# Retiming of the gated-recurrence stages within the projection loop's slot timetable

A Trainium2 kernel in Tile, reviewed for correctness before it was run.

## The reference

~~~python
import math
import jax, jax.numpy as jnp
from jax import lax
import numpy as np
D_MODEL = 1024
BATCH = 1
SEQ = 1024
DEPTH = 1
GRID_W = 64
N_HEADS_A = 8
HEAD_DIM = 64
W_ATTN = N_HEADS_A * HEAD_DIM
WIN_H = 8
WIN_W = 16
N_BLOCKS_B = 8
BLOCK_W = 64
W_LRU = N_BLOCKS_B * BLOCK_W
CONV_W = 4
C_LRU = 8.0
SPLITS = (W_ATTN, W_ATTN, W_ATTN, W_ATTN, W_LRU, W_LRU, D_MODEL, D_MODEL)
D_IN = sum(SPLITS)
ALPHA = (2 * DEPTH) ** 0.25
BETA = (8 * DEPTH) ** -0.25
LN_EPS = 1e-5
kernel_name = "hybrid_natten_rglru_deepnorm_encoder"
def layer_norm(x, g, b):
    xf = x.astype(jnp.float32)
    mu = jnp.mean(xf, axis=-1, keepdims=True)
    var = jnp.mean(jnp.square(xf - mu), axis=-1, keepdims=True)
    y = (xf - mu) * lax.rsqrt(var + LN_EPS)
    return (y * g.astype(jnp.float32) + b.astype(jnp.float32)).astype(x.dtype)
def neighbourhood_attention(q, k, v, rpb):
    B, S, H, Dh = q.shape
    rows = S // GRID_W
    kh = min(WIN_H, rows)
    r = jnp.arange(rows)
    c = jnp.arange(GRID_W)
    rs = jnp.clip(r - kh // 2, 0, rows - kh)
    cs = jnp.clip(c - WIN_W // 2, 0, GRID_W - WIN_W)
    key_r = rs[:, None] + jnp.arange(kh)[None, :]
    key_c = cs[:, None] + jnp.arange(WIN_W)[None, :]
    dr = key_r - r[:, None] + (WIN_H - 1)
    dc = key_c - c[:, None] + (WIN_W - 1)
    n_keys = kh * WIN_W
    scale = Dh ** -0.5
    q_rows = (q * scale).reshape(B, rows, GRID_W, H, Dh).transpose(1, 0, 2, 3, 4)
    def row_fn(args):
        q_row, kr, drr = args
        idx = (kr[None, :, None] * GRID_W + key_c[:, None, :]).reshape(GRID_W, n_keys)
        k_g = k[:, idx]
        v_g = v[:, idx]
        bias = rpb[:, drr[:, None, None], dc[None, :, :]]
        bias = bias.transpose(0, 2, 1, 3).reshape(H, GRID_W, n_keys).astype(jnp.float32)
        s = jnp.einsum('bqhd,bqnhd->bhqn', q_row, k_g).astype(jnp.float32) + bias[None]
        p = jax.nn.softmax(s, axis=-1).astype(v.dtype)
        return jnp.einsum('bhqn,bqnhd->bqhd', p, v_g)
    o = lax.map(row_fn, (q_rows, key_r, dr))
    return o.transpose(1, 0, 2, 3, 4).reshape(B, S, H * Dh)
def centred_depthwise_conv(u, w, b):
    S = u.shape[1]
    left = CONV_W // 2
    up = jnp.pad(u, ((0, 0), (left, CONV_W - 1 - left), (0, 0)))
    out = sum(up[:, j:j + S] * w[j] for j in range(CONV_W))
    return out + b
def _lin_combine(e1, e2):
    a1, b1 = e1
    a2, b2 = e2
    return a1 * a2, a2 * b1 + b2
def rg_lru(x, w_gate, b_gate, lam, reverse):
    B, S, W = x.shape
    xb = x.reshape(B, S, N_BLOCKS_B, BLOCK_W)
    g = jnp.einsum('bsnd,gnde->gbsne', xb, w_gate) + b_gate[:, None, None]
    g = jax.nn.sigmoid(g.astype(jnp.float32)).reshape(2, B, S, W)
    r_gate, i_gate = g[0], g[1]
    log_a = -C_LRU * jax.nn.softplus(-lam.astype(jnp.float32)) * r_gate
    a = jnp.exp(log_a)
    mult = jnp.sqrt(-jnp.expm1(2.0 * log_a))
    first = S - 1 if reverse else 0
    pos = jnp.arange(S)[None, :, None]
    mult = jnp.where(pos == first, 1.0, mult)
    bx = mult * i_gate * x.astype(jnp.float32)
    _, h = lax.associative_scan(_lin_combine, (a, bx), axis=1, reverse=reverse)
    return h.astype(x.dtype)
def hybrid_layer(x, w_in, rpb, conv_w, conv_b, gate_w, gate_b, lam, w_ba, w_bb, b_merge, w_out, ln_g, ln_b):
    B, S, D = x.shape
    proj = x @ w_in
    offs = list(np.cumsum(SPLITS)[:-1])
    q, k, v, z_a, u, z_b, g_a, g_b = jnp.split(proj, offs, axis=-1)
    hs = (B, S, N_HEADS_A, HEAD_DIM)
    attn = neighbourhood_attention(q.reshape(hs), k.reshape(hs), v.reshape(hs), rpb)
    y_a = attn * jax.nn.silu(z_a)
    u = centred_depthwise_conv(u, conv_w, conv_b)
    h = rg_lru(u, gate_w[0], gate_b[0], lam[0], False) + rg_lru(u, gate_w[1], gate_b[1], lam[1], True)
    y_b = h * jax.nn.silu(z_b)
    m = jax.nn.sigmoid(g_a + b_merge[0]) * (y_a @ w_ba) + jax.nn.sigmoid(g_b + b_merge[1]) * (y_b @ w_bb)
    out = m @ w_out
    return layer_norm(ALPHA * x + out, ln_g, ln_b)
def setup_inputs(seed: int = 0) -> dict:
    key = jax.random.key(seed)
    ks = jax.random.split(key, 16)
    f32 = jnp.float32
    D = D_MODEL
    x = jax.random.normal(ks[0], (BATCH, SEQ, D), f32)
    emb_ln_g = 1.0 + 0.01 * jax.random.normal(ks[1], (D,), f32)
    emb_ln_b = 0.01 * jax.random.normal(ks[2], (D,), f32)
    w_in = jax.random.normal(ks[3], (DEPTH, D, D_IN), f32) * D ** -0.5
    rpb = 0.1 * jax.random.normal(ks[4], (DEPTH, N_HEADS_A, 2 * WIN_H - 1, 2 * WIN_W - 1), f32)
    conv_w = jax.random.normal(ks[5], (DEPTH, CONV_W, W_LRU), f32) * CONV_W ** -0.5
    conv_b = 0.01 * jax.random.normal(ks[6], (DEPTH, W_LRU), f32)
    lru_gate_w = jax.random.normal(ks[7], (DEPTH, 2, 2, N_BLOCKS_B, BLOCK_W, BLOCK_W), f32) * BLOCK_W ** -0.5
    lru_gate_b = 0.01 * jax.random.normal(ks[8], (DEPTH, 2, 2, N_BLOCKS_B, BLOCK_W), f32)
    a_c = jax.random.uniform(ks[9], (DEPTH, 2, W_LRU), f32, 0.9, 0.999)
    a_base = a_c ** (1.0 / C_LRU)
    lru_lambda = jnp.log(a_base) - jnp.log1p(-a_base)
    w_branch_attn = jax.random.normal(ks[10], (DEPTH, W_ATTN, D), f32) * (W_ATTN ** -0.5) * BETA
    w_branch_lru = jax.random.normal(ks[11], (DEPTH, W_LRU, D), f32) * (W_LRU ** -0.5) * BETA
    b_merge = 0.01 * jax.random.normal(ks[12], (DEPTH, 2, D), f32)
    w_out = jax.random.normal(ks[13], (DEPTH, D, D), f32) * (D ** -0.5) * BETA
    ln_g = 1.0 + 0.01 * jax.random.normal(ks[14], (DEPTH, D), f32)
    ln_b = 0.01 * jax.random.normal(ks[15], (DEPTH, D), f32)
    return {"x": x, "emb_ln_g": emb_ln_g, "emb_ln_b": emb_ln_b, "w_in": w_in, "rpb": rpb,
            "conv_w": conv_w, "conv_b": conv_b, "lru_gate_w": lru_gate_w, "lru_gate_b": lru_gate_b,
            "lru_lambda": lru_lambda, "w_branch_attn": w_branch_attn, "w_branch_lru": w_branch_lru,
            "b_merge": b_merge, "w_out": w_out, "ln_g": ln_g, "ln_b": ln_b}
def reference(x, emb_ln_g, emb_ln_b, w_in, rpb, conv_w, conv_b, lru_gate_w, lru_gate_b, lru_lambda,
              w_branch_attn, w_branch_lru, b_merge, w_out, ln_g, ln_b):
    h = layer_norm(x, emb_ln_g, emb_ln_b)
    for l in range(DEPTH):
        h = hybrid_layer(h, w_in[l], rpb[l], conv_w[l], conv_b[l], lru_gate_w[l], lru_gate_b[l],
                         lru_lambda[l], w_branch_attn[l], w_branch_lru[l], b_merge[l], w_out[l],
                         ln_g[l], ln_b[l])
    return h
_drawn_inputs = setup_inputs
def setup_inputs(seed=0):
    import zlib
    import numpy as np
    out = dict(_drawn_inputs(seed))
    spreads = {}
    factors = {'emb_ln_g': 5.257,
     'emb_ln_b': 4.091,
     'rpb': 8.0,
     'conv_b': 5.943,
     'lru_gate_b': 64.0,
     'w_branch_attn': 3.997,
     'b_merge': 35.963,
     'ln_g': 33.115,
     'ln_b': 32.956}
    for name, (base, spread) in spreads.items():
        noise = np.random.default_rng([zlib.crc32(name.encode()), seed]).standard_normal(out[name].shape)
        drawn = base * np.exp(spread * noise) if base else spread * noise
        out[name] = __import__('jax').numpy.asarray(drawn.astype(out[name].dtype))
    for name, factor in factors.items():
        out[name] = (out[name] * factor).astype(out[name].dtype)
    return out
~~~

## The kernel before

This version passed the check below.

Parts that the change does not touch are left out, as marked.

~~~python
import itertools
import math
from contextlib import ExitStack
import concourse.bass as bass
import concourse.tile as tile
from concourse import mybir
from concourse._compat import with_exitstack
from concourse.masks import make_identity
F32 = mybir.dt.float32
F32R = mybir.dt.float32r
AF = mybir.ActivationFunctionType
ALU = mybir.AluOpType
P = 128
S = 1024
D = 1024
NK = D // P
H = 8
DH = 64
GR, GC = 16, 64
NT = S // P
HALF = 512
ALPHA = 2.0 ** 0.25
EPS = 1e-5
TWICE = 4.0
C_LRU = 8.0
N_PAIR = 17
WARM = 18, 4, 0
CONV_AT = (14, 31, 52, 73)
GATE_AT = (21, 31, 42, 52, 63, 73, 84, 94)
LATE_AT = (109, 109, 110, 111, 112)
HEAD_AT = 116
TOKENS_AT = ((1, 4, (4, 4, 5, 5)), (2, 5, (6, 6, 7, 7)), (3, 7, (8, 8, 9, 9)), (9, 11, (12, 12, 13, 13)))
RATES_AT = 14
LO_POOL = ("a11", "a22")
HI_POOL = ("a12", "s2", "s1", "s3", "s4")
FIRST_POOL = ("a22", "s4")
HI_ACT = (1, 2, 3, 16)
HELD = (18, 32, 37, 39, 60, 81)
U_PAIRS = (1, 6)
BLOCKS = (1, 0, 6, 4, 3, 2, 5, 7)
SCORES = (0, 1, 2, 5, 6, 7, 3, 4)
PV_LAG = 3
FILL = (16, 20, 20, 20, 20, 20, 20, 20, 12)
BIAS_W = 7 * P
SM_CW, SM_CB, SM_GB, SM_LAM, SM_BM, SM_LN, SM_N = 0, 16, 20, 36, 44, 60, 76
HALVES = ((slice(0, 64), slice(64, P)), (slice(64, P), slice(0, 64)))
TILES = [(slice(0, GR), slice(8 * i, 8 * i + 8)) for i in range(NT)]
def near(t):
    return range(max(t - 1, 0), min(t + 2, NT))
def tiled(ap, n):
    return ap[:, n * HALF:(n + 1) * HALF].rearrange("p (j r c) -> p j r c", r=GR, c=8)
def gridded(ap, n):
    return ap.rearrange("p (r j c) -> p j r c", r=GR, c=8)[:, 4 * n:4 * n + 4]
@with_exitstack
def encoder_kernel(ctx, tc, x, xt, gb1, gb, w_qk, w_v, w_s, w_ba, w_bb, w_gate, smalls, bias, w_out, out):
    nc = tc.nc
    V, A, G, PE, SP = nc.vector, nc.scalar, nc.gpsimd, nc.tensor, nc.sync
    def pool(name, side="left", **kw):
        return tc.alloc_tile_pool(name=name, bufs=1, side=side, reuse_waits="tile", **kw)
    ps0 = tc.alloc_tile_pool(name="ps0", bufs=4, space=bass.MemoryType.PSUM, reuse_waits="tile")
    psg = tc.alloc_tile_pool(name="psg", bufs=1, space=bass.MemoryType.PSUM, reuse_waits="tile")
    banks = [ps0]
    dram = tc.alloc_tile_pool(name="dram", bufs=1, space=bass.MemoryType.DRAM)
    cst = pool("cst")
    hb = pool("hb")
    wsp = pool("wsp")
    hts = [pool(f"ht{c}") for c in (4, 3, 1, 2)]
    hb12 = pool("hb12", "right")
    turns = []
    places = itertools.chain((0, 1, 2, 3, 0, 1, 3, 0, 3, 2, 1, 3, 2, 0, 1), itertools.cycle((2, 3, 0, 1)))
    def bank(name):
        if turns:
            return banks[0].tile([P, HALF], F32, tag=next(turns[0]), bufs=2, name=name)
        if banks[0] is ps0:
            return ps0.tile([P, HALF], F32, tag=f"b{next(places)}", bufs=1, name=name)
        return banks[0].tile([P, HALF], F32, tag="bank", name=name)
    h_d = dram.tile([NT, P, D], F32, name="h_d")
    v_d = dram.tile([4, P, NT, 4 * DH], F32, name="v_d")
    q_d = dram.tile([H // 2, P, 2, S], F32, name="q_d")
    k_d = dram.tile([H // 2, P, 2, S], F32, name="k_d")
    rs_d = dram.tile([H, NT, P], F32, name="rs_d")
    za_d = dram.tile([4, P, S], F32, name="za_d")
    zb_d = dram.tile([4, P, S], F32, name="zb_d")
    yb_d = dram.tile([4, P, S], F32, name="yb_d")
    ga_d = dram.tile([NK, P, S], F32, name="ga_d")
    gb_d = dram.tile([NK, P, S], F32, name="gb_d")
    few = cst.tile([P, 8], F32, name="few")
    eps_t, eps_z, warm = (few[:, c:c + 1] for c in range(3))
    smh = cst.tile([P, 16], F32, name="smh")
    ident = cst.tile([P, P], F32, name="ident")
    make_identity(nc, ident[:])
    V.memset(eps_t, EPS)
    V.memset(eps_z, EPS * TWICE * TWICE)
    A.activation(warm, eps_t, AF.Sqrt)
    kept = cst.tile([P, 8], F32, name="kept")
    sp, nsp, t0, t1, t2 = (cst.tile([P, 8], F32, name=f"sp{c}") for c in range(5))
    sm = cst.tile([P, SM_N], F32, name="sm")
    def pair(pl, shape, name, **kw):
        return [pl.tile(shape, F32R, name=f"{name}_{c}", **({**kw, "tag": kw["tag"] + c} if "tag" in kw else kw))
                for c in "hl"]
    B11 = pair(hb, [P, 4, HALF], "b11")
    B21 = pair(hb, [P, 4, HALF], "b21")
    B22 = pair(hb, [P, 4, HALF], "b22")
    B12 = pair(hb12, [P, 4, HALF], "b12")
    blocks = [[B11, B12], [B21, B22]]
    def lo_of(eng, lo, full, hi):
        eng.tensor_tensor(lo, full, hi.bitcast(F32), ALU.subtract)
    def mm3(o, ops, quantum=None, first=True, last=True):
        prods = [p for (lh, ll), (rh, rl) in ops for p in ((lh, rh), (ll, rh), (lh, rl))]
        for i, (a, b) in enumerate(prods):
            PE.matmul(o, a, b, start=first and i == 0, stop=last and i == len(prods) - 1,
                      skip_group_check=not (first and last))
            if quantum and i % quantum == quantum - 1:
                yield
    def run(gen):
        for _ in gen:
            pass
    OPS = ("a11", "a12", "s2", "s1", "s3", "s4", "a22")
    INTO = dict(s2="a11", s3="a11", a22="a11", s4="s1")
    wpl = pool("wpl", "right")
    ln = pool("ln", "right")
    order = tc.manual_schedule(engines={V.engine, A.engine, G.engine, SP.engine})
    order.__enter__()
    v_tags = [f"w{o}{c}" for o in OPS for c in "hl"] + ["a11", "a22"]
    wv = [[wsp.tile([P, HALF], F32R, tag=t, bufs=2 if t == "a22" else 1, name=f"wv{c}{k}")
           for k, t in enumerate(v_tags[8 * c:8 * c + 8])] for c in range(2)]
    gb_t = [[wsp.tile([P, HALF], F32, tag=f"s{2 * z + c + 1}", name=f"gb{z}{c}") for c in range(2)] for z in range(2)]
    wvs = [hts[0].tile([P, 4, HALF], F32, tag="ht4" + c, name=f"wvs{c}") for c in "hl"]
    gb_row = hts[2].tile([16, P], F32, tag="ht1h", name="gb_row")
    gb_col = hts[2].tile([P, 16], F32, tag="ht1l", name="gb_col")
    zero = wsp.tile([P, P], mybir.dt.bfloat16, tag="a21", name="zero")
    V.memset(zero[:], 0.0)
    clock = bank("clock")
    qk_s, qk_w = {}, {}
    def qk_load(m):
        qk_s[m] = wpl.tile([P, NK, P], F32, tag="ws", bufs=1, name=f"wqk{m}_s")
        SP.dma_start(qk_s[m][:], w_qk[m])
    def qk_hi(m):
        qk_w[m] = pair(wpl, [P, NK, P], f"wqk{m}", tag="w", bufs=2)
        A.copy(qk_w[m][0][:], qk_s[m][:])
    def qk_lo(m):
        hi, lo = qk_w[m]
        lo_of(G, lo[:], qk_s.pop(m)[:], hi[:])
    def qk_prep(m):
        qk_hi(m)
        qk_lo(m)
    xs, sts = {}, {}
    def load_x(i):
        xs[i] = ln.tile([P, D], F32, tag="x", bufs=5, name=f"x{i}")
        if i < 2:
            for sl in halves:
                SP.dma_start(xs[i][:, sl], x[i][:, sl])
        else:
            SP.dma_start(xs[i][:], x[i])
    def load_wv(c):
        for part in ((0,), (1,)) if c == 0 else ((0, 1),):
            k = 2 * (c % 2) + part[0]
            SP.dma_start(wvs[c // 2][:, k:k + len(part), :], w_v[c][:, part[0]:part[-1] + 1])
    def wv_hi(k):
        A.copy(wv[0][k][:], wvs[k // 4][:, k % 4, :])
    def wv_lo(k):
        lo_of(G, wv[1][k][:], wvs[k // 4][:, k % 4, :], wv[0][k][:])
    def warm_up(n):
        for _ in range(n):
            PE.matmul(clock[:, :P], zero[:], zero[:], start=True, stop=True)
    gps = [[psg.tile([P, HALF], F32, name=f"gps{z}{c}") for c in range(2)] for z in range(2)]
    halves = [slice(c * HALF, (c + 1) * HALF) for c in range(2)]
    def gb_spread(z, c):
        for k in range(4):
            r = 8 * z + 4 * c + k
            PE.transpose(gps[z][c][:, k * P:(k + 1) * P], gb_col[:, r:r + 1].to_broadcast([P, P]), ident[:])
    def gb_copy(z, c):
        A.copy(gb_t[z][c][:], gps[z][c][:])
    def ln_stats(i):
        st, mv, e = (ln.tile([P, n], F32, tag=f"ln{n}{c}", bufs=2, name=f"ln{i}{c}")
                     for n, c in ((12, "t"), (2, "m"), (4, "e")))
        sts[i] = st, mv, e[:, 3:4], e[:, 0:3]
        sd, ve = sts[i][2:]
        for c in range(2):
            V.bn_stats(st[:, 6 * c:6 * c + 6], xs[i][:, halves[c]])
        V.bn_aggr(mv[:], st[:].rearrange("p (c s) -> p c s", c=2))
        V.tensor_scalar(ve[:, 0:1], mv[:, 1:2], EPS, -0.5, ALU.add, ALU.mult)
    def ln_root(i):
        st, mv, sd, ve = sts[i]
        A.activation(sd, mv[:, 1:2], AF.Sqrt, bias=eps_t)
    def ln_sums(i):
        ln_stats(i)
        ln_root(i)
    def ln_rstd(i):
        st, mv, sd, ve = sts[i]
        V.reciprocal(sd, sd)
        V.tensor_scalar(ve[:, 1:2], sd, sd, ve[:, 0:1], ALU.mult, ALU.mult)
        V.tensor_scalar(sd, ve[:, 1:2], 1.5, sd, ALU.add, ALU.mult)
    def ln_v(i, c):
        z, (st, mv, sd, ve), sl = xs[i], sts[i], halves[c]
        V.scalar_tensor_tensor(z[:, sl], z[:, sl], mv[:, 0:1], gps[0][c][:], ALU.subtract, ALU.mult)
        if c == 0:
            ln_rstd(i)
        V.scalar_tensor_tensor(z[:, sl], z[:, sl], sd, gps[1][c][:], ALU.mult, ALU.add)
    def ln_scale(i):
        z, (st, mv, sd, ve) = xs[i], sts[i]
        ln_rstd(i)
        V.tensor_scalar(ve[:, 2:3], mv[:, 0:1], -1.0, sd, ALU.mult, ALU.mult)
        A.activation(z[:], z[:], AF.Identity, bias=ve[:, 2:3], scale=sd)
# ... lines 205 to 237 left out
    def load_xt(i):
        pl, tag = {4: (hts[3], "ht2h"), 5: (hts[0], "ht4h"), 7: (hts[0], "ht4l")}.get(i, (None, None))
        if pl:
            both_xt[0] = pl.tile([P, 2, NK, P], F32, tag=tag, name=f"xt{i}")
# ... lines 242 to 251 left out
    def spread(i):
        bcp[i] = pst.tile([P, HALF], F32, tag="bank", name=f"bcp{i}")
        for z, col in enumerate((sts[i][1][:, 0:1], sts[i][2])):
            PE.transpose(bcp[i][:, z * P:(z + 1) * P], col.to_broadcast([P, P]), ident[:])
    def spread_copy(i):
        bcs[i] = wsp.tile([P, 1, P], F32, tag=f"s{i - 3}", name=f"bc{i}")
# ... lines 258 to 263 left out
    def affine(i, *kks):
        for kk in kks or BOTH:
            tps[i, kk] = pst.tile([P, HALF], F32, tag="bank", name=f"tp{i}_{kk}")
# ... lines 267 to 271 left out
            if kk == 0:
                tag = ("a22", "a21", "a12", "a22")[i - 4]
                tt[i, 3] = wsp.tile([P, 4, P], F32, tag=tag, bufs=2 if tag == "a22" else 1, name=f"t3_{i}")[:]
# ... lines 275 to 297 left out
    def t_full(i):
        t12 = ln.tile([P, 2, 4, P], F32, tag="x", bufs=5, name=f"t12_{i}")
# ... lines 300 to 325 left out
    def v_hi(i):
        vs = outs["v", i] = ln.tile([P, H, 2, DH], F32R, tag="vs", bufs=2, name=f"vs{i}")
# ... lines 328 to 340 left out
    def q_hi(m, n):
        qs = outs["q", m, n] = ln.tile([P, 2, HALF], F32R, tag="vs", bufs=2, name=f"q{m}{n}")
# ... lines 343 to 350 left out
    def s_load(p, *names):
        for z, o in enumerate(names if p < N_PAIR else ()):
            if p:
                t = wsp.tile([P, 4, P], F32, tag=o, bufs=2 if o == "a22" else 1, name=f"{o}_{p}f")[:]
            else:
                if z == 0 and o == "a11":
                    both = wpl.tile([P, 2, 4, P], F32, tag="ws", bufs=1, name="a11_0f")[:]
# ... lines 358 to 362 left out
    def s_sum(p, *names):
        for o in names if p < N_PAIR else ():
            a, b, op = dict(s1=("a21", "a22", ALU.add), s2=("s1", "a11", ALU.subtract),
                            s3=("a11", "a21", ALU.subtract), s4=("a12", "s2", ALU.subtract))[o]
            t = s_a[p, o] = wsp.tile([P, 4, P], F32, tag=o, name=f"{o}_{p}f")[:]
# ... lines 368 to 473 left out
    pst = tc.alloc_tile_pool(name="pst0", bufs=4, space=bass.MemoryType.PSUM, reuse_waits="tile")
# ... lines 475 to 605 left out
    pst = tc.alloc_tile_pool(name="pst4", bufs=1, space=bass.MemoryType.PSUM, reuse_waits="tile")
    for i in (7, 6, 5, 4):
        tt[i, 4] = pst.tile([P, HALF], F32, name=f"t4_{i}")[:].rearrange("p (k t) -> p k t", k=4)
# ... lines 609 to 617 left out
    t_lo(4, 4)
    q_lo(1, 1)
    t_hi(5, 4)
    t_last(6)
    t_hi(6, 4)
    t_lo(5, 4)
    s_lo(0, "s1")
    s_lo(0, "s3")
    q_store(1, 1)
    t_last(7)
    t_hi(7, 4)
    t_lo(6, 4)
    t_lo(7, 4)
    for pl in (ln, wpl, hb12, pst, ps0):
        pl.release()
    psd = tc.alloc_tile_pool(name="psd", bufs=1, space=bass.MemoryType.PSUM, reuse_waits="tile")
    banks[0] = tc.alloc_tile_pool(name="ps6", bufs=6, space=bass.MemoryType.PSUM, reuse_waits="tile")
    ev = pool("ev", "right")
    lru = pool("lru", "right")
    ups, ucs, hsum = {}, {}, {}
    def take_u(m0):
        for m in (m0, m0 + 1):
            up = lru.tile([P, S + 32], F32, tag="up", bufs=2, name=f"up{m}")
            V.memset(up[:, 0:2], 0.0)
            V.memset(up[:, S + 2:S + 3], 0.0)
            ups[m] = up
        def consume(mi, n, add, o):
            dst = gridded(ups[m0 + mi][:, 2:2 + S], n)
            if add is None:
                A.copy(dst, tiled(o[:], 0))
            else:
                V.tensor_tensor(dst, tiled(add[:], 0), tiled(o[:], 0), ALU.add)
            return []
        return consume
    def take_zg(dst, m0, name, col=None):
        def consume(mi, n, add, o, c=None):
            c = o if c is None else c
            if add is not None:
                V.tensor_tensor(c[:], add[:], o[:], ALU.add)
            z = ev.tile([P, HALF], F32, tag="z", bufs=5, name=f"{name}{m0}{mi}{n}")
            def squash():
                bias = {} if col is None else dict(bias=smh[:, col + m0 + mi:col + m0 + mi + 1])
                A.activation(z[:], c[:], AF.Tanh, scale=0.5, **bias)
            def store():
                if col is None:
                    V.scalar_tensor_tensor(z[:], z[:], 1.0, c[:], ALU.add, ALU.mult)
                SP.dma_start(dst[m0 + mi][:, n * HALF:(n + 1) * HALF], z[:])
            return [squash, store]
        return consume
    def take_q():
        def consume(mi, n, add, o, c=None):
            c = o if c is None else c
            if add is not None:
                V.tensor_tensor(c[:], add[:], o[:], ALU.add)
            t = lru.tile([P, 2, HALF], F32R, tag=("us0", "r", "i", "us1")[2 * mi + n], name=f"q2{mi}{n}")
            def high():
                A.activation(t[:, 0, :], c[:], AF.Copy, scale=0.125)
            def store():
                V.scalar_tensor_tensor(t[:, 1, :], c[:], 0.125, t[:, 0, :].bitcast(F32), ALU.mult, ALU.subtract)
                SP.dma_start(q_d[2 + mi][:, :, halves[n]], t[:].bitcast(F32))
            return [high, store]
        return consume
    def take_k(m0):
        def consume(mi, n, add, o, c=None):
            c = o if c is None else c
            if add is not None:
                V.tensor_tensor(c[:], add[:], o[:], ALU.add)
            tag, w = ("uc", S) if (mi, n) == (1, 1) else ("up", S + 3)
            t = lru.tile([P, w], F32R, tag=tag, bufs=2, name=f"k{m0}{mi}{n}")
            hi, lo = t[:, :HALF], t[:, HALF:S]
            def high():
                A.copy(hi, c[:])
            def store():
                lo_of(V, lo, c[:], hi)
                SP.dma_start(k_d[m0 + mi][:, :, halves[n]], t[:, :S].rearrange("p (z f) -> p z f", z=2).bitcast(F32))
            return [high, store]
        return consume
    todo = {}
    def at(slot, pos, f):
        todo.setdefault((slot, pos), []).append(f)
    def conv_stage(t, slot):
        cw = SM_CW + 4 * t
        def begin():
            uc = lru.tile([P, S], F32, tag="uc", bufs=2, name=f"uc{t}")
            gs = ev.tile([P, 4, P], F32, tag="z", bufs=5, name=f"gw{t}")
            SP.dma_start(gs[:], w_gate[t])
            ucs[t] = [uc, [None, None], None, gs]
            A.activation(uc[:], ups[t][:, 0:S], AF.Identity, bias=sm[:, SM_CB + t:SM_CB + t + 1], scale=sm[:, cw:cw + 1])
        def tap(j):
            uc = ucs[t][0]
            V.scalar_tensor_tensor(uc[:], ups[t][:, j:j + S], sm[:, cw + j:cw + j + 1], uc[:], ALU.mult, ALU.add)
        def split(b):
            uc, us = ucs[t][:2]
            own, other = HALVES[b]
            us[b] = lru.tile([P, S], F32R, tag=f"us{b}", name=f"us{t}_{b}")
            A.copy(us[b][own], uc[own])
        def split_lo(b):
            uc, us = ucs[t][:2]
            own, other = HALVES[b]
            lo_of(V, us[b][other], uc[own], us[b][own])
        def weights():
            gw = ucs[t][2] = pair(lru, [P, 4, P], f"gw{t}", tag="gw")
            A.copy(gw[0][:], ucs[t][3][:])
        def weights_lo():
            hi, lo = ucs[t][2]
            lo_of(G, lo[:], ucs[t][3][:], hi[:])
        at(slot, 1, begin)
        for j in range(1, 4):
            at(slot + j, 1, lambda j=j: tap(j))
        at(slot + 2, 1, weights)
        at(slot + 3, 1, weights_lo)
        at(slot + 5, 1, lambda: split(0))
        at(slot + 6, 0, lambda: split_lo(0))
        at(slot + 6, 1, lambda: split(1))
        at(slot + 7, 0, lambda: split_lo(1))
    def gate_stage(t, d, slot):
        g = {}
        def gates(b):
            uc, us, gw, _ = ucs[t]
            if b == 0:
                for c in "ria":
                    g[c] = lru.tile([P, S], F32, tag=c, name=f"{c}{t}_{d}")
            o = psd.tile([P, 2, HALF], F32, tag="gates", name=f"g{t}{d}{b}")
            for n in range(2):
                for z, w in enumerate(gw):
                    PE.matmul(o[:, n, :], w[:, 2 * d + b, :], us[b][:, n * HALF:(n + 1) * HALF], start=z == 0, stop=z == 1)
            g["o"] = o[:].rearrange("p n f -> p (n f)")
        def sigmoid(b, c):
            own, other = HALVES[b]
            src = own if c == "r" else other
            col = SM_GB + (d * 2 + b) * 4 + t
            A.activation(g[c][own], g["o"][src], AF.Sigmoid, bias=sm[src, col:col + 1])
        def gated_input():
            G.tensor_tensor(g["i"][:], g["i"][:], ucs[t][0][:], ALU.mult)
        def decay():
            A.activation(g["a"][:], g["r"][:], AF.Exp, scale=nsp[:, d * 4 + t:d * 4 + t + 1])
        def growth():
            w = g["w"] = lru.tile([P, S], F32, tag="wh", bufs=2, name=f"w{t}_{d}")
            A.activation(w[:], g["r"][:], AF.Tanh, scale=sp[:, d * 4 + t:d * 4 + t + 1])
        def square():
            A.activation(g["r"][:], g["a"][:], AF.Square)
        def left():
            V.scalar_tensor_tensor(g["w"][:], g["r"][:], 1.0, g["w"][:], ALU.add, ALU.mult)
        def root():
            A.activation(g["w"][:], g["w"][:], AF.Sqrt)
        def tables():
            A.activation(warm, eps_t, AF.Sigmoid)
        def inputs():
            first = S - 1 if d else 0
            V.memset(g["w"][:, first:first + 1], 1.0)
            G.tensor_tensor(g["w"][:], g["i"][:], g["w"][:], ALU.mult)
        def scan():
            st = -1 if d else 1
            w = g["w"]
            V.tensor_tensor_scan(w[:, ::st], g["a"][:, ::st], w[:, ::st], 0.0, ALU.mult, ALU.add)
            if d == 0:
                hsum[t] = w
        def fetch():
            for n in range(2):
                zs = g["out", n] = ev.tile([P, HALF], F32, tag="z", bufs=5, name=f"zs{t}_{n}")
                SP.dma_start(zs[:], zb_d[t][:, n * HALF:(n + 1) * HALF])
        def total():
            V.tensor_tensor(hsum[t][:], g["w"][:], hsum[t][:], ALU.add)
        def gated(n):
            zs = g["out", n]
            V.tensor_tensor(tiled(zs[:], 0), gridded(hsum[t][:], n), tiled(zs[:], 0), ALU.mult)
            SP.dma_start(yb_d[t][:, n * HALF:(n + 1) * HALF], zs[:])
        for b in range(2):
            at(slot + 2 * b, 1, lambda b=b: gates(b))
            for c in "ri":
                at(slot + 2 * b + 1, 1, lambda b=b, c=c: sigmoid(b, c))
        at(slot + 4, 0, gated_input)
        at(slot + 4, 1, decay)
        at(slot + 5, 1, growth)
        at(slot + 7, 0, square)
        at(slot + 9, 0, left)
        at(slot + 9, 1, root)
        at(slot + 10, 0, tables)
        at(slot + 10, 0, inputs)
        at(slot + 11, 0, scan)
        if d:
            at(slot + 10, 1, fetch)
            at(slot + 11, 1, total)
            for n in range(2):
                at(slot + 12 + n, 0, lambda n=n: gated(n))
    late, b_w, heads = {}, {}, {}
    def late_pools():
        lru.release()
        late["wb"] = pool("wb", "right")
        late["ybp"] = pool("ybp", "right")
        late["yb"] = pair(late["ybp"], [P, 4, S], "yb")
        b_load(1, 0)
    def yb_load(t):
        SP.dma_start(late["yb"][1][:, t, :].bitcast(F32), yb_d[t])
    def yb_hi(t):
        hi, lo = late["yb"]
        A.copy(hi[:, t, :], lo[:, t, :].bitcast(F32))
    def yb_lo(t):
        hi, lo = late["yb"]
        lo_of(V, lo[:, t, :], lo[:, t, :].bitcast(F32), hi[:, t, :])
    def b_load(which, j):
        if j < NK:
            st = b_w[which, j] = ev.tile([P, 4, P], F32, tag="z", bufs=5, name=f"wb{which}{j}")
            SP.dma_start(st[:], (w_ba, w_bb)[which][j])
    def b_split(which, j, eng=None):
        if j < NK:
            st = b_w[which, j]
            hi, lo = b_w[which, j] = pair(late["wb"], [P, 4, P], f"wb{which}{j}", tag="wb", bufs=2)
            if eng is A:
                A.copy(hi[:], st[:])
            else:
                G.tensor_copy(hi[:], st[:])
            lo_of(G, lo[:], st[:], hi[:])
    def head_pool():
        for _ in range(2):
            hts.pop().release()
        late["hd"] = pool("hd", "right")
    def head_start():
        late["hd0"] = pool("hd0", "right")
        load_q(0)
    def load_q(h):
        hd = late["hd" if h % 2 else "hd0"]
        q = hd.tile([P, S], F32R, tag="qs", name=f"qs{h}")
        bt = hd.tile([P, BIAS_W], F32, tag="bias", name=f"bias{h}")
        SP.dma_start(q[:].bitcast(F32), q_d[h // 2][HALVES[h % 2][0]].rearrange("p z s -> (p z) s"))
        SP.dma_start(bt[:], bias[h])
        heads[h] = q, bt
    def load_k(h):
        k = late["hd"].tile([P, 2, S], F32R, tag="ks", bufs=2, name=f"ks{h}")
        SP.dma_start(k[:].rearrange("p z s -> p (z s)").bitcast(F32),
                     k_d[h // 2][HALVES[h % 2][0]].rearrange("p z s -> p (z s)").unsqueeze(1).to_broadcast([DH, 2, 2 * S]))
        heads[h] = heads[h][0], k, heads[h][1]
    def load_head(h):
        if h < H:
            load_q(h)
            load_k(h)
    def gates_a(j):
        return lambda: take_zg(ga_d, 2 * j, "ga", 0)
    def gates_b(j):
        return lambda: take_zg(gb_d, 2 * j, "gb", 8)
    takes = [take_q, lambda: take_u(0), lambda: take_zg(zb_d, 0, "zb"), lambda: take_zg(za_d, 0, "za"), gates_a(0), gates_a(1),
             lambda: take_u(2), gates_b(0), lambda: take_zg(zb_d, 2, "zb"), gates_a(2), gates_b(1),
             lambda: take_k(0), gates_a(3), lambda: take_k(2), lambda: take_zg(za_d, 2, "za"), gates_b(2), gates_b(3)]
    ln_row, hw = [], {}
    def gains_in():
        for z in range(2):
            t = lru.tile([P, D], F32, tag="wh", bufs=2, name=f"ln_row{z}")
            SP.dma_start(t[:], gb1[:, z].broadcast_to([P, D]))
            ln_row.append(t)
    def tokens_in(i, tag):
        hw[i] = lru.tile([P, D], F32, tag=tag, bufs=2 if tag == "uc" else 1, name=f"hw{i}")
        SP.dma_start(hw[i][:], x[i])
    def tokens_scaled(i):
        n = 2 * i - 8
        A.activation(hw[i][:], hw[i][:], AF.Identity, bias=kept[:, n:n + 1], scale=kept[:, n + 1:n + 2])
    def tokens_gained(i, z, c):
        t = hw[i][:, halves[c]]
        G.tensor_tensor(t, t, ln_row[z][:, halves[c]], (ALU.mult, ALU.add)[z])
    def tokens_out(i):
        SP.dma_start(h_d[i], hw[i][:])
    for i, tag, (s0, s1, later) in zip(range(4, NT), ("a", "uc", "uc", "a"), TOKENS_AT):
        at(s0, 1, lambda i=i, tag=tag: tokens_in(i, tag))
        at(s1, 1, lambda i=i: tokens_scaled(i))
        for slot, (c, z) in zip(later, itertools.product(BOTH, BOTH)):
            at(slot, 1, lambda i=i, z=z, c=c: tokens_gained(i, z, c))
        at(later[-1] + 2, 1, lambda i=i: tokens_out(i))
    at(TOKENS_AT[0][0], 1, gains_in)
    at(RATES_AT, 1, lambda: next(rates))
    for t, slot in enumerate(CONV_AT):
        conv_stage(t, slot)
    for n, slot in enumerate(GATE_AT):
        gate_stage(n // 2, n % 2, slot)
    at(LATE_AT[0], 1, late_pools)
    at(LATE_AT[0] + 1, 1, lambda: b_load(1, 1))
    at(LATE_AT[0] + 2, 1, lambda: b_split(1, 0))
    at(LATE_AT[0] + 7, 1, lambda: b_split(1, 1))
    for t, slot in enumerate(LATE_AT[1:]):
        at(slot, 1, lambda t=t: yb_load(t))
        at(slot + 2, 1, lambda t=t: yb_hi(t))
        at(slot + 3, 0, lambda t=t: yb_lo(t))
    for n in BOTH:
        at(HEAD_AT - 1, 1, lambda n=n: g_load(1, 0, n))
    at(HEAD_AT, 1, head_pool)
    at(HEAD_AT, 1, lambda: load_k(0))
    at(HEAD_AT, 1, lambda: load_head(1))
    at(HEAD_AT - 3, 1, head_start)
    RHS = dict(a11=B11, s2=T2, s3=T3, s1=T1, a12=B21, a22=T4, s4=B22)
    ue, ub, takers = {}, {}, {}
    def evacuate(p, k):
        if p < 0:
            return []
        bk, take = ub[p], takers[p]
        def u(c):
            ue[c] = ev.tile([P, HALF], F32, tag=f"u{c}", name=f"u{c}_{p}")
            return ue[c][:]
        x = bk["a11"]
        if k == 0:
            A.copy(u(1), x[:])
        elif k == 1:
            return take(0, 0, ue[1], bk["a12"])
        elif k == 2:
            A.copy(u(2), x[:])
        elif k == 3:
            A.copy(u(3), bk["s1"][:])
        elif k == 4:
            return take(1, 1, ue[3], x, **({} if p in U_PAIRS else dict(c=bank(f"c22_{p}"))))
        elif k == 5:
            return take(0, 1, ue[2], bk["s1"])
        else:
            return take(1, 0, None, x)
        return []
    def product(p, k):
        o = OPS[k]
        into = INTO.get(o, o)
        if into == o:
            ub[p][o] = bank(f"{o}_{p}")
        run(mm3(ub[p][into][:], [([t[:, c, :] for t in s_w[p, o]], [t[:, c, :] for t in RHS[o]]) for c in range(4)],
                first=into == o, last=o in ("a12", "s4", "a22")))
    mt = {}
    def g_load(which, j, n, **kw):
        if j < NK:
            g = mt[which, j, n] = ev.tile([P, HALF], F32, name=f"g{which}{j}{n}", **(kw or dict(tag="z", bufs=5)))
            SP.dma_start(g[:], (ga_d, gb_d)[which][j][:, n * HALF:(n + 1) * HALF])
    def b_group(which, j, n, y, o, ks=range(4)):
        yield from mm3(o[:], [([t[:, k, :] for t in b_w[which, j]], [t[k, n][:] if which == 0 else t[:, k, halves[n]] for t in y])
                              for k in ks],
                       quantum=1, first=ks[0] == 0, last=ks[-1] == 3)
    def b_gate(which, j, n, o):
        sl = slice(n * HALF, (n + 1) * HALF)
        g = mt.pop((which, j, n))
        if which == 1:
            m1 = late["m", j, n] = late["mp"].tile([P, HALF], F32, tag=f"m{j}{n}", name=f"m1{j}{n}")
            V.scalar_tensor_tensor(m1[:], g[:], 1.0, o[:], ALU.add, ALU.mult)
        else:
            V.scalar_tensor_tensor(o[:], g[:], 1.0, o[:], ALU.add, ALU.mult)
    def ending(k):
        if k == 0:
            for pl in (hts.pop(), hts.pop(), wsp, hb):
                pl.release()
            late["mp"] = pool("mp")
        if k == 2:
            b_load(1, 2)
            for n in range(2):
                g_load(1, 1, n)
        if k < 2:
            late["o", k] = bank(f"mb10{k}")
            run(b_group(1, 0, k, late["yb"], late["o", k]))
        if 0 < k < 3:
            b_gate(1, 0, k - 1, late["o", k - 1])
    squashes, stores, lows = [], {}, []
    for slot in range(7 * N_PAIR + 4):
        p, k = divmod(slot, 7)
        if k == 0 and p < N_PAIR:
            takers[p], ub[p] = takes[p](), {}
        done = (p, k - 1) if k else (p - 1, 6)
# ... lines 973 to 1002 left out
    pst = tc.alloc_tile_pool(name="pst", bufs=1, space=bass.MemoryType.PSUM, reuse_waits="tile")
    yb = late["yb"]
    yap = pool("yap")
    ya = [{(k, n): yap.tile([P, HALF], F32R, tag=f"y{z}{k}{n}", name=f"ya{z}{k}{n}") for k in range(4) for n in BOTH}
          for z in BOTH]
    at0 = pool("at0")
    acc = [pst.tile([P, HALF], F32, tag=f"acc{g}", name=f"acc{g}") for g in range(2)]
    probs = [[at0.tile([P, P * len(near(t))], F32, name=f"p{z}_{t}") for t in range(NT)] for z in range(2)]
    vvs, sums, scs, tps, pts, attns, rsb, gates = {}, {}, {}, {}, {}, {}, {}, {}
    def load_v(hp):
        if hp < 4:
            vvs[hp] = at0.tile([P, NT, 2, 2 * DH], F32R, tag="vv", bufs=2, name=f"vv{hp}")
            SP.dma_start(vvs[hp][:].rearrange("p b e c -> p b (e c)").bitcast(F32), v_d[hp])
    def score(h, t):
        q, k, _ = heads[h]
        keys = slice(near(t).start * P, near(t).stop * P)
        o = scs[h, t] = pst.tile([P, HALF], F32, tag="s", bufs=2, name=f"s{h}_{t}")
        for z in range(2):
            PE.matmul(o[:, :P * len(near(t))], q[:, t * P:(t + 1) * P], k[:, z, keys], start=z == 0, stop=z == 1)
    def biased(h, t):
        w = P * len(near(t))
        b0 = 0 if t == 0 else 5 * P if t == NT - 1 else 2 * P
        if h not in sums:
            sums[h] = [at0.tile([P, 2 * NT], F32, tag=f"sum{c}", bufs=2, name=f"sum{c}{h}")[:, :NT] for c in "ms"]
        o = scs.pop((h, t))
        s = scs[h, t] = at0.tile([P, 3 * P], F32, tag="sc", bufs=2, name=f"sc{h}_{t}")
# ... lines 1029 to 1034 left out
    def turned(h, b):
        tp = tps[h, b] = pst.tile([P, HALF], F32, tag="tp", bufs=2, name=f"pt{h}_{b}")
# ... lines 1037 to 1060 left out
    def finish_a(h, g):
        rsb["t", g] = ev.tile([P, HALF], F32, tag=f"u{1 + g}", name=f"pvt{h}_{g}")
        A.copy(rsb["t", g][0:64], acc[g][64:128, :])
    def finish_v(h, g):
        hp, e = divmod(h, 2)
        if hp not in attns:
            attns[hp] = at0.tile([P, S], F32, tag="attn", name=f"attn{hp}")
# ... lines 1068 to 1073 left out
    def sums_out(h):
        r = at0.tile([NT, P], F32, tag="rs", bufs=2, name=f"rs{h}")
        A.copy(r[:], sums[h][2][0:NT, 3 * P:])
        SP.dma_start(rs_d[h], r[:])
    def sums_in(h):
        hp, e = divmod(h, 2)
        if e == 0:
            rsb[hp] = at0.tile([P, S], F32, tag="rsb", name=f"rsb{hp}")
        row = rs_d[h].rearrange("t q -> (t q)").rearrange("(o f) -> o f", o=1)
        SP.dma_start(rsb[hp][64 * e:64 * e + 64, :], row.broadcast_to([64, S]))
    def load_za(hp):
        gates[hp] = at0.tile([P, S], F32, tag="za", name=f"za{hp}")
# ... lines 1086 to 1106 left out
    def filler():
        for j in range(1, NK):
# ... lines 1109 to 1111 left out
            for n in range(2):
                g_load(1, j + 1, n)
                o = pst.tile([P, HALF], F32, tag="mb", bufs=2, name=f"mb1{j}{n}")
# ... lines 1115 to 1121 left out
    for unit in range(-NT, H * NT + PV_LAG):
# ... lines 1123 to 1171 left out
        if unit == H * NT:
# ... lines 1173 to 1176 left out
            def w_load(o, c):
                k, n = ("b11", "b12", "b21", "b22").index(o) // 2 * 4 + c, int(o[2]) - 1
                t = raw[o, c] = wop.tile([P, HALF], F32, tag=f"{o}{c}", name=f"w{o}_{c}")
# ... lines 1180 to 1191 left out
    RING = ("mb", "mb", "s", "tp", "acc0", "s", "tp", "acc1")
    def ring(slot, name):
        tag = RING[slot % 8]
        return pst.tile([P, HALF], F32, tag=tag, bufs=1 if tag[0] == "a" else 2, name=name)
    def place(key, pl, tag, kind=F32R, **kw):
        return pl.tile([P, HALF], kind, tag=tag, name="".join(map(str, key)), **kw)
# ... lines 1198 to 1275 left out
    def z_load(p, r, n, pl, tag, **kw):
        z = zs[p, r, n] = pl.tile([P, HALF], F32, tag=tag, name=f"z{p}{r}{n}", **kw)
        SP.dma_start(z[:], h_d[p + 4 * r][:, halves[n]])
    def gb_load(c, n):
        t = gbs[c, n] = late["wb"].tile([P, HALF], F32, tag="wb" + "hl"[c], bufs=2, name=f"gb{c}{n}")
# ... lines 1281 to 1317 left out
    def small(name, n, tag, bufs):
        return zp.tile([P, n], F32, tag=tag, bufs=bufs, name=name)
# ... lines 1320 to 1353 left out
    MEANWHILE = {(1, 1): lambda: (third_gained(), A), (2, 1): lambda: (iter(()), V)}
# ... lines 1355 to 1387 left out
    IN_BANK = {(0, 0): 33, (1, 0): 34, (0, 1): 37, (3, 0): None}
# ... lines 1389 to 1425 left out
    FIRST = [("a11", "b11"), ("a12", "b21"), ("s2", "t2")]
    REST = [("s1", 0), ("s1", 1), ("s4", 0), ("s4", 1), ("s1", 2), ("s3", 0), ("s4", 2), ("a22", 0), ("s1", 3), ("s3", 1),
            ("s4", 3), ("a22", 1), ("s3", 2), ("a22", 2), ("s3", 3), ("a22", 3)]
    OTHER = dict(s1="t1", s4="b22", s3="t3", a22="t4")
    plan = [(a, b, p) for a, b in FIRST for p in range(4)] + [(a, OTHER[a], p) for a, p in REST]
    EVAC = dict(a11=first, a12=upper_left, s2=lambda p: begun(zs[p, 0, 1], banksX[p]),
# ... lines 1432 to 1458 left out
    for slot in range(16 + len(plan)):
# ... lines 1460 to 1466 left out
        if slot == 16:
            zp = pool("zp")
            eps_h = zp.tile([P, 1], F32, name="eps_h")
# ... lines 1470 to 1509 left out
def _bias_layout():
# ... lines 1511 to 1513 left out
    R = np.arange(GR)[:, None, None, None, None]
# ... lines 1515 to 1524 left out
def kernel(**inputs):
    import numpy as np
    import concourse.bacc as bacc
    from concourse.bass_utils import run_bass_kernel_spmd
    g = {k: np.asarray(v) for k, v in inputs.items()}
    f = np.float32
    w_in = g["w_in"][0]
# ... lines 1532 to 1570 left out
    for name, a in args.items():
        a = np.ascontiguousarray(a)
        arrays[f"in_{name}_dram"] = a
        aps.append(nc.dram_tensor(f"in_{name}_dram", a.shape, mybir.dt.from_np(a.dtype), kind="ExternalInput").ap())
    o = nc.dram_tensor("out_0_dram", (NT, P, D), F32, kind="ExternalOutput").ap()
# ... lines 1576 to 1585 left out
~~~

## The change

The recurrence chain of each gate stage is tightened. The `left`, `root`, `tables` and `inputs` steps move one slot earlier, and the scan follows in the second half of `slot + 10`, so each scan ends sooner after its gates. The second stage starts at slot 32 instead of 31, so it begins after the first stage's scan. The arithmetic is unchanged; only the order in which work is issued to the engines moves.

~~~diff
--- before.py
+++ after.py
@@ -25,9 +25,9 @@
 C_LRU = 8.0
 N_PAIR = 17
 WARM = 18, 4, 0
 CONV_AT = (14, 31, 52, 73)
-GATE_AT = (21, 31, 42, 52, 63, 73, 84, 94)
+GATE_AT = (21, 32, 42, 52, 63, 73, 84, 94)
 LATE_AT = (109, 109, 110, 111, 112)
 HEAD_AT = 116
 TOKENS_AT = ((1, 4, (4, 4, 5, 5)), (2, 5, (6, 6, 7, 7)), (3, 7, (8, 8, 9, 9)), (9, 11, (12, 12, 13, 13)))
 RATES_AT = 14
@@ -789,13 +789,13 @@
         at(slot + 4, 0, gated_input)
         at(slot + 4, 1, decay)
         at(slot + 5, 1, growth)
         at(slot + 7, 0, square)
-        at(slot + 9, 0, left)
-        at(slot + 9, 1, root)
-        at(slot + 10, 0, tables)
-        at(slot + 10, 0, inputs)
-        at(slot + 11, 0, scan)
+        at(slot + 8, 0, left)
+        at(slot + 8, 1, root)
+        at(slot + 9, 0, tables)
+        at(slot + 9, 0, inputs)
+        at(slot + 10, 1, scan)
         if d:
             at(slot + 10, 1, fetch)
             at(slot + 11, 1, total)
             for n in range(2):
~~~

## The check

The check is the build for the chip, then a run in the instruction-level simulator with its race detector on. The run must end, and the outputs must be finite and agree with the reference within bounds. The ways it can end:

A. it passes
B. a data race: two accesses to the same memory (SBUF, PSUM or DRAM) that nothing orders, a PSUM bank conflict among them
C. a semaphore race: a wait that different increments can meet, or an increment or clear that is not ordered with a wait and can change what the wait sees
D. deadlock or hang: instructions wait on each other for ever, whether the build finds the cycle, the simulator stops, or the run times out
E. NaN or inf turns up in an output or on the way
F. wrong values: finite, but they differ from the reference by more than the check allows
G. a read of memory that was never written or still holds another tile's data, or an access out of bounds
H. the build refuses the kernel: no space, an operand or instruction that the hardware rules do not allow, or a check of the builder such as low-precision accumulation
I. the chip stops the program with an error

## The review, before the run

The change alters emission order only. The risks are therefore data order inside a stage, and slots of single-buffer tags under the fixed engine order of `tc.manual_schedule(engines={V.engine, A.engine, G.engine, SP.engine})`.

**Order inside a stage.** `square` is at +7, `left` at (+8,0), `root` at (+8,1), `inputs` at (+9,0) and `scan` at (+10,1). For d=1, `total` is at (+11,1) and the `gated` calls are at +12 and +13. Every producer is still emitted before its consumer. `fetch` shares (+10,1) with `scan` but touches other tiles. Safe.

**Tags r, i, a.** Stage 0 (slot 21) last reads r at 29, i at 30 and a at (31,1). Stage 1 (slot 32) first writes r and i at 33 and a at 36. Stage 2 (slot 42) writes r and i at 43 and a at 46, after stage 1's last reads at 40, 41 and 42. Safe.

**Tag `wh`, two slots.** `hsum[0]` lives until `gated(1)` at slot 45. Stage 2's `growth` is at 47. Safe.

**Tags `uc`, `us0`, `us1`.** Conv 1 writes `us0` at 36 and `us1` at 37. Stage 1 reads the old ones at 32 and 34. `uc` has two slots. Safe.

**Tag `gw`, one slot each for `gwh` and `gwl`.** This deserves the least trust. `pair(lru, [P, 4, P], f"gw{t}", tag="gw")` passes no `bufs`, and the pool has `bufs=1`. `CONV_AT[1]` is still 31, so `weights` for t=1 runs at (33,1) and issues `A.copy(gw[0][:], ucs[t][3][:])`. That first write needs the slot of t=0's `gwh`, which is released only after all its readers. The last readers are stage 1's `gates(1)` matmuls.

Before the change, stage 1 started at 31:
- `gates(0)` was at (31,1).
- Both b=0 sigmoids were at (32,1).
- The `gw` copy and `gates(1)` were both at (33,1).

The copy was emitted before `gates(1)`, because the conv stages are registered first. It could still wait for those matmuls: the sigmoids that free their PSUM tile were already earlier on ScalarE.

With the stage at 32:
- `gates(0)` is at (32,1).
- At (33,1) the list holds conv 1's `weights` before `sigmoid(0,"r")` and `sigmoid(0,"i")`.
- `gates(1)` is at (34,1).

ScalarE's order is now the `gw` copy and then the two sigmoids. `gates(1)` needs `psd.tile([P, 2, HALF], F32, tag="gates", ...)`. `psd` has `bufs=1`, and the tile holds 4 KiB per partition, two PSUM banks. It is freed only when both b=0 sigmoids have read it. The waits close a ring:

1. The copy into the new `gwh` waits for the `gates(1)` matmuls on the old `gwh`.
2. Those matmuls wait for the `gates` PSUM slot, which the b=0 sigmoids must release.
3. The sigmoids stand behind the copy in ScalarE's fixed order.

No step can start. Reordering PE does not help, because the matmul lacks its destination. The later pairs do not have this: conv 52 with gate 52 and conv 73 with gate 73 keep the sigmoids at +1 and the copy at +2. Only t=0 has lost the alignment, since 31 became 32 without moving `CONV_AT`.

**Escape considered.** The ring dissolves if the manual order has ended before this loop, or if the omitted loop body does not run each `todo` list in append order. No exit from `order` is visible. The `tables` step, a dummy Sigmoid activation placed to preload a table set, fits a fixed ScalarE order.

**Other items.** `fetch` for t=0 takes two of the five `z` slots at 42 instead of 41. The omitted lines prevent a full count there, but any fault would also be a slot wait. Shapes, dtypes, matmul start and stop flags and numerics are untouched. Tile still derives the semaphores and the PSUM ordering, so no race is introduced.

Chances: A 9%, B 1%, C 1%, D 85%, E 0.5%, F 1%, G 1%, H 1%, I 0.5%.

Forecast: D.

## The result

The version deadlocked.

~~~text
DeadlockException: Deadlock detected!
Tile gw1_h_1930 (needed by I-1932, InstTensorCopy from kernel.py::720) is waiting for a slot of tag 'gwh' of pool 'lru' (bufs=1); all of that tag's slots are held by gw0_h_1495.
Tile g011_1956 (needed by I-1957, InstMatmult from kernel.py::743) is waiting for a slot of tag 'gates' of pool 'psd' (bufs=1); all of that tag's slots are held by g010_1904.
If the tiles on a line above must be live at the same time, raise bufs= for their tag or give some of them another tag.
  line 1576, in kernel: with tile.TileContext(nc, schedule_with_timeline_sim=True) as tc:
~~~

## The repair

A later version passed the same check. Against the failing version:

~~~diff
--- before.py
+++ after.py
@@ -20,19 +20,20 @@
 NT = S // P
 HALF = 512
 ALPHA = 2.0 ** 0.25
 EPS = 1e-5
 TWICE = 4.0
 C_LRU = 8.0
 N_PAIR = 17
 WARM = 18, 4, 0
 CONV_AT = (14, 31, 52, 73)
-GATE_AT = (21, 32, 42, 52, 63, 73, 84, 94)
+BUSY = 31
+GATE_AT = (21, 31, 42, 52, 63, 73, 84, 94)
 LATE_AT = (109, 109, 110, 111, 112)
 HEAD_AT = 116
 TOKENS_AT = ((1, 4, (4, 4, 5, 5)), (2, 5, (6, 6, 7, 7)), (3, 7, (8, 8, 9, 9)), (9, 11, (12, 12, 13, 13)))
 RATES_AT = 14
 LO_POOL = ("a11", "a22")
 HI_POOL = ("a12", "s2", "s1", "s3", "s4")
 FIRST_POOL = ("a22", "s4")
 HI_ACT = (1, 2, 3, 16)
 HELD = (18, 32, 37, 39, 60, 81)
@@ -784,20 +785,20 @@
             SP.dma_start(yb_d[t][:, n * HALF:(n + 1) * HALF], zs[:])
         for b in range(2):
             at(slot + 2 * b, 1, lambda b=b: gates(b))
             for c in "ri":
                 at(slot + 2 * b + 1, 1, lambda b=b, c=c: sigmoid(b, c))
         at(slot + 4, 0, gated_input)
         at(slot + 4, 1, decay)
         at(slot + 5, 1, growth)
         at(slot + 7, 0, square)
-        at(slot + 8, 0, left)
-        at(slot + 8, 1, root)
+        at(slot + 8 + (slot == BUSY), 0, left)
+        at(slot + 8 + (slot == BUSY), int(slot != BUSY), root)
         at(slot + 9, 0, tables)
         at(slot + 9, 0, inputs)
         at(slot + 10, 1, scan)
         if d:
             at(slot + 10, 1, fetch)
             at(slot + 11, 1, total)
             for n in range(2):
                 at(slot + 12 + n, 0, lambda n=n: gated(n))
     late, b_w, heads = {}, {}, {}
~~~

## Which parts matter

Each of these was run through the same check:

- only the part of the repair at lines 29 to 29 (from `GATE_AT = (21, 32, 42, 52, 63, 73, 84, 94)`) of the failing version: passed the check

## Why

The first fault line is `GATE_AT = (21, 32, 42, 52, 63, 73, 84, 94)`, left beside an unchanged `CONV_AT = (14, 31, 52, 73)`. The retimed offsets `slot + 8` to `slot + 10` play no part.

**The tiles.** `gw = ucs[t][2] = pair(lru, [P, 4, P], f"gw{t}", tag="gw")` gives tags `gwh` and `gwl` one slot each. The weights of t=0 are read by the gate stages at `GATE_AT[0]` and `GATE_AT[1]`. The second of these is t=0, d=1. The PSUM tag `gates` of `psd` also has one slot.

**Emission order in the failing version.** Conv stages are registered before gate stages, and `at` appends.

- (32,1): `gates(0)` of stage t=0, d=1 writes `g010`.
- (33,1): conv 1's `weights` issues `A.copy(gw[0][:], ucs[t][3][:])`, the first write of `gw1_h`.
- (33,1): then `sigmoid(0, "r")` and `sigmoid(0, "i")`, the readers of `g010`, both on ScalarE.
- (34,1): `gates(1)` writes `g011` and is the last reader of `gw0_h`.

**The ring.** In code order the copy comes before the sigmoids, and the sigmoids before `gates(1)`.

1. The copy needs the `gwh` slot, held by the older tile `gw0_h`. That tile is released only after `gates(1)`, which comes later in the code.
2. `gates(1)` needs the `gates` slot, held by the older tile `g010`. That tile is released only after the two sigmoids.
3. The sigmoids stand behind the copy in ScalarE's order, which `tc.manual_schedule(engines={V.engine, A.engine, G.engine, SP.engine})` fixes.

The message states the first two steps: `gw1_h` waits while `gw0_h` holds, and `g011` waits while `g010` holds. The third step is not printed. It follows from the code, and it fits that the message lists no slot wait for a sigmoid.

**Why the earlier version built.** With the stage at 31, the sigmoids were at (32,1) and the copy at (33,1). The copy was still emitted before `gates(1)`, at the same position, and had to wait for it. The sigmoids were already in front of the copy, so `g010` could be freed. The matmuls, on PE, then had their PSUM destination, so they ran and released `gw0_h`.

**The repair.** `GATE_AT = (21, 31, 42, 52, 63, 73, 84, 94)` is the cure. It puts the sigmoids back in front of the copy. The run of that part alone passed with `left`, `root`, `tables`, `inputs` and `scan` all at the retimed offsets. The `BUSY` expressions, which shift `left` and `root` for the stage at 31, therefore have nothing to do with the deadlock.

The repair removes the cycle; it does not quiet the check. The dependence on alignment remains, however: the copy still waits for matmuls emitted after it, and it works only while the b=0 sigmoids precede it on ScalarE. The later pairs, conv and gate at 52 and at 73, have that alignment.

**Other remedies, not run.** `CONV_AT[1]` could move to 32 with the stage. The tag `gw` could get `bufs=2`, at 2 KiB per partition for each of the two tags. Whether `lru` has that room is not shown. A second `gates` slot would need two more PSUM banks, while `psd` (two) and `ps6` (six) already account for all eight.

The omitted slot loop and the end of the manual order are not printed. The message fits both being as assumed here.

## On a chip

The build finds the cycle, so no program reaches a chip. If the same order were issued with the waits that slot reuse needs, it would hang: the Trainium skill's PSUM page describes ScalarE's queue as strict FIFO, so the sigmoids could not pass the waiting copy. No chip run is shown.

## The review in hindsight

The forecast and the cause were both right. The deciding step was to compare two timetables that share a resource, not only the stages with each other: "`CONV_AT[1]` is still 31, so `weights` for t=1 runs at (33,1)". From there the review listed ScalarE's order, "the `gw` copy and then the two sigmoids", and closed the ring through the single `gates` slot. The tool names exactly those two slots.

It also saw that the earlier version emitted the copy before `gates(1)` too, and that the copy could wait there with the sigmoids already in front. That separates the shifted stage from the retimed offsets, which it found safe, and the run of line 29 alone confirms the separation. It held back 9% for the case that the manual order had ended or that a `todo` list is not run in append order, which the printed lines leave open. No real flaw stands in the argument.

## What to carry to other kernels

When one stage in a slot timetable moves, check it against every other timetable that writes a tag the stage reads, not only against its own kind. For each single-slot tag, find the new tile's first write and the old tile's last reader. If the write is emitted first on an engine with a fixed order, list what stands behind it on that engine, and ask whether the last reader needs any of it. A shift of one slot can close such a ring although every stage is still correctly ordered inside.
